# A change to a kernel

A Trainium2 kernel in raw Bass. Each change is traced through the code before it is run; then its result is given, and at the end why.

## The inputs

From the reference program:

~~~python
D_MODEL = 1024
BATCH = 1
SEQ = 256
DEPTH = 2
MIX_WIDTH = D_MODEL
HEAD_DIM = 64
ATTN_WIDTH = D_MODEL // 2
N_Q_HEADS = ATTN_WIDTH // HEAD_DIM
N_KV_HEADS = N_Q_HEADS // 4
KV_WIDTH = N_KV_HEADS * HEAD_DIM
WINDOW = 128
BLOCK = 128
ROPE_THETA = 500000.0
ROPE_DIM = HEAD_DIM // 4
CONV_WIDTH = D_MODEL // 4
CONV_K = 3
POOL_WIDTH = D_MODEL // 4
POOL_WINDOWS = (2, 4, 8, 16)
POOL_GROUP = POOL_WIDTH // len(POOL_WINDOWS)
IN_WIDTH = ATTN_WIDTH + 2 * KV_WIDTH + 3 * CONV_WIDTH + POOL_WIDTH
IN_SPLITS = (ATTN_WIDTH,
             ATTN_WIDTH + KV_WIDTH,
             ATTN_WIDTH + 2 * KV_WIDTH,
             ATTN_WIDTH + 2 * KV_WIDTH + CONV_WIDTH,
             ATTN_WIDTH + 2 * KV_WIDTH + 2 * CONV_WIDTH,
             ATTN_WIDTH + 2 * KV_WIDTH + 3 * CONV_WIDTH)
PEER_HEADS = 8
PEER_NKEYS = 128
PEER_EXPERTS = PEER_NKEYS * PEER_NKEYS
PEER_QDIM = 256
PEER_TOPK = 16
PEER_CHUNK = 128
EPS = 1e-6
MASK_VALUE = -1e30
RMS_EPS = 1e-6
Q_BLOCK = 128
def setup_inputs(seed=0):
    out = dict(first_inputs(seed))
    for name, value in second_inputs(seed + 1).items():
        if name != "x":
            out[name + "_2"] = value
    return out
def setup_inputs(seed=0):
    import zlib
    import numpy as np
    out = dict(_drawn_inputs(seed))
    spreads = {}
    factors = {'norm1_g': 3.192,
     'norm2_g': 20.043,
     'q_norm_g': 8.0,
     'k_norm_g': 8.0,
     'attn_sink': 8.0,
     'mla_q_norm_2': 5.907,
     'mla_kv_norm_2': 2.963,
     'pool_scale': 2.942,
     'rel_bias_2': 3.349,
     'norm_mix_post_2': 6.021,
     'norm_mlp_pre_2': 5.667,
     'norm_mlp_post_2': 6.268,
     'diff_lambda_2': 6.849,
     'diff_subln_2': 8.0}
    for name, (base, spread) in spreads.items():
        noise = np.random.default_rng([zlib.crc32(name.encode()), seed]).standard_normal(out[name].shape)
        drawn = base * np.exp(spread * noise) if base else spread * noise
        out[name] = __import__('jax').numpy.asarray(drawn.astype(out[name].dtype))
    for name, factor in factors.items():
        out[name] = (out[name] * factor).astype(out[name].dtype)
    return out
~~~

## The kernel

This version passes the check below. Parts that the changes do not touch are left out, as marked.

~~~python
from contextlib import ExitStack
import numpy as np
import concourse.bass as bass
from concourse import mybir
F32 = mybir.dt.float32
F32R = mybir.dt.float32r
I32 = mybir.dt.int32
U32 = mybir.dt.uint32
ALU = mybir.AluOpType
ACT = mybir.ActivationFunctionType
X = mybir.AxisListType.X
P = 128
D = 1024
S = 256
T = S // P
KD = D // P
DEPTH = 2
# ... lines 18 to 23 left out
NKEYS = 128
PLACES = 2
# ... lines 26 to 36 left out
BUCKETS = 32
# ... lines 38 to 47 left out
        self.at, self.per, self.base = {}, {}, {}
# ... lines 49 to 69 left out
class Signal:
    def __init__(self, sem, a=0, b=0, step=1, primed=0):
        self.sem, self.step, self.primed = sem, step, primed
        self.per = {"a": a, "b": b}
        self.base = {"a": 0, "b": DEPTH * a}
    def at(self, block, l, k):
        return self.sem, (self.base[block] + l * self.per[block] + k) * self.step + self.primed
    def two_before(self, block, l, k):
        return self.sem, self.base[block] + l * self.per[block] + k
class Region:
    def __init__(self, tensor, start=0):
        self.t, self.at = tensor, start
    def take(self, *shape):
        n = int(np.prod(shape))
        v = self.t[:, self.at:self.at + n]
        self.at += n
        if len(shape) == 2:
            v = v.rearrange("p (a b) -> p a b", a=shape[0])
        elif len(shape) == 3:
            v = v.rearrange("p (a b c) -> p a b c", a=shape[0], b=shape[1])
        elif len(shape) == 4:
            v = v.rearrange("p (a b c d) -> p a b c d", a=shape[0], b=shape[1], c=shape[2])
        return v
# ... lines 93 to 138 left out
def two_blocks(nc, io, out):
    ctx = ExitStack()
    with ctx:
        def sem(name):
            return ctx.enter_context(nc.semaphore(name))
        def sb(name, shape, dt=F32):
            return ctx.enter_context(nc.sbuf_tensor(name, shape, dt))
        acc = ctx.enter_context(nc.psum_tensor("acc", [P, 2, 4, S], F32))
        prob_ps = ctx.enter_context(nc.psum_tensor("prob_ps", [P, 2, 512], F32))
        turn_ps = ctx.enter_context(nc.psum_tensor("turn_ps", [P, 2, 512], F32))
# ... lines 149 to 158 left out
        v_hi = Signal(sem("v_hi"), a=NKEYS)
        v_lo = Signal(sem("v_lo"), a=NKEYS)
# ... lines 161 to 179 left out
        pairs_ready = Signal(sem("pairs_ready"), a=2)
        gated_rows = Signal(sem("gated_rows"), a=S // TOKG)
# ... lines 182 to 188 stand in the diff
        gelu_done = Signal(sem("gelu_done"), a=NKEYS)
        wt_ready = Signal(sem("wt_ready"), a=NKEYS)
        v_used = Signal(sem("v_used"), a=NKEYS)
        u_in = [Signal(sem(f"u_in{q}"), a=NKEYS // PLACES, step=16) for q in range(PLACES)]
        v_in = [Signal(sem(f"v_in{q}"), a=NKEYS // PLACES, step=16) for q in range(PLACES)]
# ... lines 194 to 203 left out
        t5_in = sem("t5_in")
        t5_row = sem("t5_row")
        t5_kept = sem("t5_kept")
        t5_out = sem("t5_out")
# ... lines 208 to 213 stand in the diff
        ident = sb("ident", [P, P])
        iota = sb("iota", [P, P])
        small = sb("small", [P, 1024])
        with ExitStack() as first:
            arena, slab, hT = (first.enter_context(nc.sbuf_tensor(n, shape, F32)) for n, shape in
                               (("arena", [P, ARENA]), ("slab", [P, 2, 4096]), ("hT", [P, KD, S])))
        with ExitStack() as second:
            def half(name, shape, dt=F32R):
                return second.enter_context(nc.sbuf_tensor(name, shape, dt))
            half("beside_gates", [P, NKEYS * S + D + 2 * S], F32)
            hTr = half("hTr", [P, 2, KD, S])
            wtr = half("wtr", [P, 2, 2, S])
            half("beside_experts", [P, 4096], F32)
            utr = half("utr", [P, 2, 2, D])
            vr = half("vr", [P, 2, D])
        expert_u = slab[:, 0, 0:2 * D].rearrange("p (q d) -> p q d", q=PLACES)
        expert_v = slab[:, 0, 2 * D:4 * D].rearrange("p (q d) -> p q d", q=PLACES)
        sr = Region(small)
# ... lines 232 to 310 left out
        bias = rd.take(8, T, S)
        causal = rd.take(T, S)
# ... lines 313 to 318 left out
        g_at = rd.at
        gates = rd.take(T, NB * D)
        uT_at = g_at
        q_at = rd.at
# ... lines 323 to 325 left out
        brT = Region(arena, q_at).take(12, S)
# ... lines 327 to 329 left out
        relu_b = Region(arena, rd.at - 2048).take(2, 4, S)
# ... lines 331 to 334 left out
        assert rd.at <= ARENA, rd.at
        with ExitStack() as third:
            def place(name, *shape, dt=F32R):
                return third.enter_context(nc.sbuf_tensor(name, [P, *shape], dt))
            place("beside_weights", qk_at, dt=F32)
            w_hi01 = place("w_hi01", 2, 2048)
            hm_hi_r = place("hm_hi_r", KD, S)
            place("beside_tokens", uT_at - qk_at - 6144, dt=F32)
            uTr = place("uTr", 2, FF // P, S)
            place("beside_relu", hi_at - uT_at - 2 * (FF // P) * S, dt=F32)
            w_hi2 = place("w_hi2", 2048)
            place("beside_high", ARENA - hi_at - 2048, dt=F32)
            slab_lo = place("slab_lo", 2, 4096)
# ... lines 348 to 365 stand in the diff
                            k=lambda hh: kT[64 * hh:64 * hh + 64, :],
                            v=lambda hh, kt: z[:, kt, 640 + 64 * hh:704 + 64 * hh], dv=64,
                            scale=HD ** -0.5, mask=lambda hh: window)
            if g < 4:
                return dict(q=lambda hh, t: dqT[64 * hh:64 * hh + 64, g, t * P:t * P + P],
                            k=lambda hh: dkT[64 * hh:64 * hh + 64, g, :],
                            v=lambda hh, kt: dv[:, kt, g * P:g * P + P], dv=128,
                            scale=HD ** -0.5, mask=lambda hh: bias[:, g])
            if g < 6:
                h0 = 2 * (g - 4)
                return dict(q=lambda hh, t: mqT[:, h0 + hh, t * P:t * P + P],
                            k=lambda hh: mkT[:, h0 + hh, :],
                            v=lambda hh, kt: mv[:, kt, (h0 + hh) * P:(h0 + hh) * P + P], dv=128,
                            scale=128 ** -0.5, mask=lambda hh: bias[:, DH + h0 + hh])
            h0 = 2 * (g - 6)
            return dict(q=lambda hh, t: qmT[0:LQ, h0 + hh, t * P:t * P + P],
                        k=lambda hh: kmT[0:LQ, h0 + hh, :],
                        v=lambda hh, kt: kv[:, kt, (h0 + hh) * 128 + NOPE:(h0 + hh) * 128 + 128], dv=64,
                        scale=LQ ** -0.5, mask=lambda hh: causal)
# ... lines 385 to 402 left out
            sp.sem_inc(passed["sp"], 1)
# ... lines 404 to 406 left out
        def packed(block, l, name, n=4096, k=None, width=512):
            src = io[f"pack_{block}"][l][:, PACK_AT[block][name]:PACK_AT[block][name] + n]
# ... lines 409 to 414 left out
        def slabs_a(sp, l):
            for i, name in enumerate(SLABS["a"]):
                wait_slab_free(sp, "a", l, i)
                if name == "in3":
                    halves = packed("a", l, name, n=2048, k=KD, width=256)
# ... lines 420 to 426 stand in the diff
            for q in range(PLACES):
# ... lines 428 to 434 stand in the diff
                sp.wait_ge(*v_lo.at("a", l, i - 1))
                sp.sem_inc(passed["sp"], 1)
                sp.dma_start(expert_v[:, q], v[i]).then_inc(v_in[q].sem, 16)
            next_u(2, 0)
            with sp.Fori(0, NKEYS // 2 - 2) as it:
                for q in range(2):
                    next_u(it * 2 + (3 + q), (3 + q) % 2)
                    next_v(it * 2 + (2 + q), q)
            next_u(NKEYS - 1, 1)
            next_v(NKEYS - 2, 0)
            next_v(NKEYS - 1, 1)
        def mlp_raw(name, where=slab):
            ks = KD if name.startswith("up") else 4
            v = where[:, slabs.buf("b", name), :]
            return lambda h: v[:, 2048 * h:2048 * h + 2048].rearrange("p (k n) -> p k n", k=ks)
        def mlp_source(name, l):
            src = io["pack_b"][l][:, PACK_AT["b"][name]:PACK_AT["b"][name] + 4096]
            return lambda h: src[:, 2048 * h:2048 * h + 2048]
        def mlp_high(u):
            return w_hi[u % 3].rearrange("p (k n) -> p k n", k=KD if u < 16 else 4)
        def mlp_operand(u, part):
            return mlp_high(u) if part == 0 else mlp_raw(MLP[u // 2], slab_lo)(u % 2)
        def slabs_b(sp, l):
            for i, name in enumerate(SLABS["b"]):
                if name in MLP[2:]:
                    sp.wait_ge(*mlp_half.at("b", l, MLP.index(name) - 1))
                    sp.sem_inc(passed["sp"], 1)
                else:
                    wait_slab_free(sp, "b", l, i)
                if name == "misc":
                    halves = packed("b", l, name, n=KD * 416, k=KD, width=416)
# ... lines 466 to 480 left out
        block_ = ctx.enter_context(nc.Block())
# ... lines 482 to 488 stand in the diff
            with sp.Fori(0, DEPTH) as l:
# ... lines 490 to 492 left out
                sp.sem_inc(passed["sp"], 1)
            sp.wait_ge(*layer_done.at("b", DEPTH - 1, 1))
# ... lines 495 to 497 left out
        def _(pe):
            def matmul_nat(dst, lhs, w, n):
                for t in range(T):
                    for k in range(KD):
                        ins = pe.matmul(dst[:, t, 0:n], lhs[:, k, t * P:t * P + P], w(k),
                                        start=(k == 0), stop=(k == KD - 1))
                return ins
            def w8(block, name):
                v = slab_at(name, block).rearrange("p (k n) -> p k n", k=KD)
                return lambda k, a=0, n=512: v[:, k, a:a + n]
            def gemm_nat(block, l, use, name=None, a=0, n=512, lhs=None):
# ... lines 509 to 512 left out
                dst = acc_nat(accs.buf(block, use))
# ... lines 514 to 548 left out
            def turn_probs(block, l, g):
                p = sm_of(block)[:, g % 2]
                pe.wait_ge(*p_ready.at(block, l, g + 1))
                for i in range(2):
                    use = f"pt{g}_{i}"
                    pe.wait_ge(*probs.free_at(block, l, use))
                    for u in range(2):
                        for kt in range(2):
                            ins = pe.transpose(prob_ps[:, probs.buf(block, use), (2 * u + kt) * P:(2 * u + kt + 1) * P],
                                               p[:, 2 * i + u, kt * P:kt * P + P], ident[:])
                    ins.then_inc(probs.full_sem(block, use), 1)
            def values(block, l, g):
# ... lines 561 to 565 left out
                for hh in range(2):
                    pe.wait_ge(*probs.emptied_at(block, l, f"pt{g}_{hh}"))
                    for t in range(T):
                        for kt in range(2):
                            u = 2 * hh + t
                            ins = pe.matmul(turn_ps[:, b, u * P:u * P + d["dv"]], pt[:, u, kt, :], d["v"](hh, kt),
# ... lines 572 to 574 left out
            for r in (accs, turns, probs):
                for f in r.free:
# ... lines 577 to 583 stand in the diff
                    w = w8("a", use)
                    pe.wait_ge(*slabs.full_at("a", l, use))
                    pe.wait_ge(*accs.free_at("a", l, use))
                    for k in range(KD):
                        ins = pe.matmul(acc_nat(accs.buf("a", use))[:, 0, :], cbc[:, k, :], w(k),
                                        start=(k == 0), stop=(k == KD - 1))
# ... lines 590 to 600 left out
                for t in range(T):
                    for k in range(KD):
                        pe.matmul(acc[:, b, t, :], hT[:, k, t * P:t * P + P], w(k, 0, 256),
                                  start=(k == 0), stop=(k == KD - 1))
                for j in range(2):
                    ins = columns_T(acc[:, b, 2 + j, :], w, hT, 256 + j * P)
# ... lines 607 to 658 left out
                def route(c):
# ... lines 660 to 662 left out
                    for t in range(T):
                        for j in range(4):
                            ins = pe.matmul(acc[:, b, 2 * t + j // 2, (j % 2) * P:(j % 2) * P + P],
                                            pqT[:, c % 2, j, t * P:t * P + P], keysT[:, j % 2, :],
                                            start=True, stop=True)
                    ins.then_inc(accs.full_sem("a", f"s{c}"), 1)
# ... lines 669 to 674 stand in the diff
                turn("a", l, "pairs1", [pairs[:, 2, t, :] for t in range(T)])
                with pe.Fori(0, S // TOKG // STEP) as it:
                    for j in range(STEP):
                        n = it * STEP + j
# ... lines 679 to 681 left out
                        for q in range(TOKG):
                            ins = pe.matmul(prob_ps[:, j % 2, q * P:q * P + P], rows[:, j % 2, 1, q, :], rows[:, j % 2, 0, q, :],
                                            start=True, stop=True)
                        ins.then_inc(gates_full.sem, 1)
# ... lines 686 to 701 stand in the diff
                    if not (isinstance(i, int) and i < 2):
                        pe.wait_ge(*gelu_done.at("a", l, i - 1))
                    for k in range(KD):
                        for n, (uh, hh) in enumerate(HALVES):
                            ins = pe.matmul(prob_ps[:, m % 2, 0:S], utr[:, m % 2, uh, k * P:k * P + P], hTr[:, hh, k, :],
                                            start=(k == 0 and n == 0), stop=(k == KD - 1 and n == 2))
                    ins.then_inc(am_full.sem, 1)
                def combine(i, m, first=False, last=False):
# ... lines 710 to 717 left out
                    if last:
                        ins.then_inc(y_full.sem, 1)
# ... lines 720 to 739 stand in the diff
                combine(NKEYS - 2, 2)
# ... lines 741 to 757 stand in the diff
                wait_turned("b", l, "h_2", "h_3")
                gemm_T("b", l, "dq")
# ... lines 760 to 902 left out
        def keep_turned(eng, block, l, use, dst, rows=P, n=512):
# ... lines 904 to 907 left out
            copy(eng, dst, src).then_inc(turns.free_sem(block, use), 1)
        def copy(eng, dst, src):
            return eng.copy(dst, src) if eng is nc.scalar else eng.tensor_copy(dst, src)
        def keep_probs(eng, block, l, g, i):
# ... lines 912 to 914 left out
            copy(eng, dst, prob_ps[:, probs.buf(block, use), :]).then_inc(probs.free_sem(block, use), 1)
        @block_.scalar
        def _(act):
            act = nc.scalar
            def load(sem, dst, src):
                act.dma_start(dst, src).then_inc(sem, 16)
            def wide(row, n):
                return row.unsqueeze(0).broadcast_to([P, n])
            def keep_acc(block, l, use, *pairs):
                act.wait_ge(*accs.full_at(block, l, use))
                for dst, src in pairs[:-1]:
                    act.copy(dst, src)
                act.copy(*pairs[-1]).then_inc(accs.free_sem(block, use), 1)
            def nat(block, use, n=512):
                return acc_nat(accs.buf(block, use), n)
            def whole(block, use):
                return acc[:, accs.buf(block, use)]
            def exps(block, l, g):
# ... lines 933 to 936 left out
                for u in range(4):
                    ins = act.activation(s[:, g % 2, u], s[:, g % 2, u], ACT.Exp, bias=nm[:, g % 2, u:u + 1],
                                         accum_out=den[:, g % 2, u:u + 1])
                ins.then_inc(p_ready.sem, 1)
            load(consts_in, ident[:], io["k_ident"])
            load(consts_in, iota[:], io["k_iota"])
            with nc.allow_non_contiguous_dma(reason="a vector with one element a partition"):
                load(consts_in, posi.bitcast(I32), io["positions"][0].rearrange("(t p) -> p t", p=P))
                load(consts_in, posi2.bitcast(I32), io["positions_2"][0].rearrange("(t p) -> p t", p=P))
                load(consts_in, cT, io["c"][0].rearrange("(k p) -> p k", p=P))
            load(consts_in, freqs, wide(io["k_freqs"], 24))
            load(consts_in, neghalf, wide(io["k_neghalf"], 32))
            act.wait_ge(consts_in, 16 * N_CONSTS)
            act.activation(csg, cT, ACT.Exp, scale=-1.0).then_inc(c_exp, 1)
            act.wait_ge(angle_ready, 1)
            act.activation(sinA.rearrange("p t e -> p (t e)"), redu[:, 0:16], ACT.Sin)
# ... lines 953 to 959 stand in the diff
                load(pr, gain2, wide(io["norm2_g"][l], D))
                load(pr, qg, wide(io["q_norm_g"][l], HD))
                load(pr, kg, wide(io["k_norm_g"][l], HD))
                load(pr, sinks, wide(io["attn_sink"][l], 8))
                with nc.allow_non_contiguous_dma(reason="a vector with one element a partition"):
                    for k in range(3):
                        load(pr, conv_w[:, :, k], io["conv_w"][l][k].rearrange("(c p) -> p c", p=P))
                    load(pr, pool_s, io["pool_scale"][l].rearrange("(c p) -> p c", p=P))
                pw = io["pool_w"][l].rearrange("(a b) c e -> b c a e", b=2)
                for b in range(2):
                    load(pr, pool_wt[64 * b:64 * b + 64], pw[b])
                load(pr, keys0, io["peer_keys"][l].rearrange("f k d -> k f d"))
                load(pr, window, io["k_window"])
                load(pr, pool_m.rearrange("p t g s -> p (t g s)"), io["k_pool"])
# ... lines 974 to 1001 left out
                    keep_acc("a", l, f"wq{c}", (pqT[:, c % 2], whole("a", f"wq{c}")))
# ... lines 1003 to 1026 stand in the diff
                        act.wait_ge(*wt_ready.at("a", l, i - 1))
                    act.activation(ga[:, m % 2, :], prob_ps[:, m % 2, 0:S], ACT.Gelu).then_inc(gelu_done.sem, 1)
                def v_high(i, m, place):
                    act.wait_ge(*v_in[m % 2].at("a", l, place + 1))
# ... lines 1031 to 1063 stand in the diff
                for dst, name in ((wpost, "norm_mix_post_2"), (wmpre, "norm_mlp_pre_2"),
                                  (wmpost, "norm_mlp_post_2")):
                    load(pr, dst, wide(io[name][l], D))
                load(pr, subln, wide(io["diff_subln_2"][l], P))
                load(pr, cqg, wide(io["mla_q_norm_2"][l], QR))
                load(pr, ckvg, wide(io["mla_kv_norm_2"][l], KVR))
                load(pr, dlam.rearrange("p a e -> p (a e)"), wide(io["diff_lambda_2"][l].rearrange("a e -> (a e)"), 4 * HD))
                load(pr, lamc, wide(io["k_lam"][l], 2))
# ... lines 1072 to 1130 left out
                def slab_high(i):
                    act.wait_ge(*slabs.full_at("b", l, MLP[i]))
                    for u in (2 * i, 2 * i + 1):
# ... lines 1134 to 1141 left out
                        act.copy(mlp_high(u), mlp_raw(MLP[i])(u % 2)).then_inc(mlp_hi.sem, 1)
                slab_high(0)
                for g in range(4):
                    act.wait_ge(*turns.full_at("b", l, f"hm_{g}"))
                    act.copy(hm_r[0][:, 2 * g:2 * g + 2].rearrange("p k s -> p (k s)"),
                             turn_ps[:, turns.buf("b", f"hm_{g}"), :]).then_inc(hm_hi.sem, 1)
# ... lines 1148 to 1160 left out
        def _(pool):
            def inverse_roots(block, l, k, n):
# ... lines 1163 to 1169 stand in the diff
                nc.gpsimd.sem_inc(passed["pool"], 1)
                with nc.gpsimd.Fori(0, S // TOKG // STEP) as it:
                    nc.gpsimd.tensor_copy(second_keys, pairsT[:, 1, bass.ds(it * (STEP * TOKG), STEP * TOKG)])
                    nc.gpsimd.drain()
                    for j in range(STEP):
                        n = it * STEP + j
# ... lines 1176 to 1183 left out
            with nc.gpsimd.Fori(0, DEPTH) as l:
# ... lines 1185 to 1187 left out
        def _(dve_):
            dve = nc.vector
            def mean_squares(rows, scratch, n, at=0):
                for t in range(T):
                    ins = dve.tensor_tensor_reduce(scratch[:, t], rows[:, t], rows[:, t], 1.0 / n, EPS, ALU.mult,
                                                   ALU.add, var[:, at + t:at + t + 1])
# ... lines 1194 to 1206 left out
            def modulated(block, l, k, gain, shift):
                scaled(block, l, k, hn, x, gain)
                dve.drain()
                dve.tensor_tensor(hn[:, :, :], hn[:, :, :], spread(shift, 1, T), ALU.add).then_inc(h_ready.sem, 1)
# ... lines 1211 to 1220 left out
            def masked(block, l, g):
# ... lines 1222 to 1232 left out
                if block == "a":
# ... lines 1234 to 1239 left out
                    dve.tensor_tensor(es2, nm2, sink, ALU.add).then_inc(sm_ready.sem, 1)
# ... lines 1241 to 1276 left out
            dve.tensor_scalar(csg, csg, 1.0, None, ALU.add)
# ... lines 1278 to 1287 left out
            dve.tensor_scalar(turnsN, ang, 1.0 / (2 * np.pi), None, ALU.mult)
            dve.drain()
            dve.tensor_scalar(turnsN, turnsN, ROUND_MAGIC, None, ALU.add)
            dve.drain()
            dve.tensor_scalar(turnsN, turnsN, ROUND_MAGIC, None, ALU.subtract)
            dve.drain()
            for part in (TWO_PI_HI, TWO_PI_MID, TWO_PI_LO):
                dve.scalar_tensor_tensor(ang, turnsN, -part, ang, ALU.mult, ALU.add)
# ... lines 1296 to 1300 left out
            dve.tensor_tensor(absr, absr, redu, ALU.min)
            dve.drain()
# ... lines 1303 to 1309 stand in the diff
                for i in range(12):
                    use = f"ada{i}"
                    dve.wait_ge(*accs.full_at("a", l, use))
                    m = mod[:, i // 2, (i % 2) * 512:(i % 2) * 512 + 512]
                    dve.tensor_tensor(m, acc_nat(accs.buf("a", use))[:, 0, :], m, ALU.add)\
# ... lines 1315 to 1317 left out
                for gain, sc in ((gain1, mod[:, 1]), (gain2, mod[:, 4])):
                    dve.scalar_tensor_tensor(gain, sc, 1.0, gain, ALU.add, ALU.mult)
# ... lines 1320 to 1370 left out
                mean_squares(x, hn, D).then_inc(var_ready.sem, 1)
# ... lines 1372 to 1434 left out
                dve.tensor_tensor(hTr[:, 1], hT[:], hTr[:, 0].bitcast(F32), ALU.subtract).then_inc(htr_lo.sem, 1)
                dve.wait_ge(*top_exp.at("a", l, 1))
                dve.tensor_reduce(dsum, gflat, X, ALU.add)
# ... lines 1438 to 1445 left out
                with dve.Fori(0, S // TOKG // STEP) as it:
                    dve.tensor_copy(turn_keys, pairsT[:, :, bass.ds(it * (STEP * TOKG), STEP * TOKG)])
                    dve.drain()
                    for j in range(STEP):
                        n = it * STEP + j
# ... lines 1451 to 1457 left out
                                          ALU.is_equal).then_inc(gated_rows.sem, 1)
                    dve.drain()
# ... lines 1460 to 1467 stand in the diff
                    g = ga[:, m % 2, :]
                    dve.tensor_tensor(g, g, row, ALU.mult)
# ... lines 1470 to 1472 left out
                    dve.tensor_tensor(wtr[:, m % 2, 1], g, wtr[:, m % 2, 0].bitcast(F32), ALU.subtract)\
                        .then_inc(wt_ready.sem, 1)
                def v_low(i, m):
                    dve.wait_ge(*v_hi.at("a", l, i + 1))
                    dve.tensor_tensor(vr[:, 1], expert_v[:, m % 2], vr[:, 0].bitcast(F32), ALU.subtract)\
# ... lines 1478 to 1483 left out
                with dve.Fori(0, NKEYS // 4 - 1) as it:
                    for j in range(4):
                        i = it * 4 + (3 + j)
# ... lines 1487 to 1489 left out
                weighted(NKEYS - 1, 3)
                v_low(NKEYS - 1, 3)
                dve.wait_ge(*y_full.at("a", l, 1))
                yflat = y_ps.rearrange("p t n s -> p t (n s)")
                dve.tensor_tensor(hn[:, :, :], yflat, spread(gate2, 1, T), ALU.mult)
# ... lines 1495 to 1508 stand in the diff
                scaled("b", l, 1, bn, x, wpre).then_inc(h_ready.sem, 1)
                for g in (1, 3):
# ... lines 1511 to 1516 left out
                dve.tensor_reduce(ldot, prod, X, ALU.add).then_inc(lam_dot.sem, 1)
                dve.tensor_scalar(subln, subln, lamc[:, 1:2], None, ALU.mult)
                dve.wait_ge(*lam_exp.at("b", l, 1))
# ... lines 1520 to 1525 stand in the diff
                    masked("b", l, g + 1)
# ... lines 1527 to 1626 left out
                mean_squares(x, bn, D).then_inc(var_ready.sem, 1)
                scaled("b", l, 5, bn, x, wmpre).then_inc(h_ready.sem, 1)
                def slab_low(i):
                    for u in (2 * i, 2 * i + 1):
                        dve.wait_ge(*mlp_hi.at("b", l, u + 1))
                        dve.tensor_tensor(mlp_operand(u, 1), mlp_raw(MLP[i])(u % 2), mlp_high(u).bitcast(F32),
                                          ALU.subtract).then_inc(mlp_lo.sem, 1)
# ... lines 1634 to 1639 left out
                for i in range(16):
                    if i < 15:
                        slab_low(i + 1)
                    if i < 8:
# ... lines 1644 to 1650 left out
                        dve.tensor_tensor(ul, r, uh.bitcast(F32), ALU.subtract).then_inc(u_ready.sem, 1)
# ... lines 1652 to 1655 left out
def constants():
    tok = np.arange(S)
    rel = tok[:, None] - tok[None, :]
    def tiles(m):
        return np.ascontiguousarray(m.reshape(T, P, S).transpose(1, 0, 2)).astype(np.float32)
    pool = np.zeros((S, 4, S), np.float32)
# ... lines 1662 to 1666 left out
    n = np.arange(S)
    nf = np.maximum(n, 1).astype(np.float32)
    large = 16 + (np.log(nf / np.float32(16)) / np.float32(np.log(64.0)) * np.float32(16)).astype(np.int32)
    bucket = np.where(n < 16, n, np.minimum(large, BUCKETS - 1))
    onehot = np.zeros((BUCKETS, 512), np.float32)
    for r in range(511):
        onehot[bucket[max(255 - r, 0)], r] = 1.0
    lam = [0.8 - 0.6 * np.exp(-0.3 * l) for l in range(DEPTH)]
    return {
        "k_ident": np.eye(P, dtype=np.float32),
        "k_flip": np.ascontiguousarray(np.eye(P, dtype=np.float32)[::-1]),
        "k_iota": np.broadcast_to(np.arange(P, dtype=np.float32), (P, P)).copy(),
        "k_window": tiles(np.where(np.abs(rel) <= 128, 0.0, NEG)),
        "k_causal": tiles(np.where(rel >= 0, 0.0, NEG)),
        "k_pool": np.ascontiguousarray(pool.reshape(T, P, 4 * S).transpose(1, 0, 2)).reshape(P, T * 4 * S),
        "k_onehot": onehot,
        "k_freqs": np.concatenate([500000.0 ** (-np.arange(0, 16, 2) / 16), 10000.0 ** (-np.arange(16) * 2.0 / 32)]).astype(np.float32),
# ... lines 1684 to 1689 stand in the diff
        parts = []
        for name in SLABS["a"]:
# ... lines 1692 to 1694 left out
        out.append(np.concatenate(parts, axis=1))
    return np.stack(out)
def folded(w):
    return w.reshape(-1, P, w.shape[1]).transpose(1, 0, 2).reshape(P, -1)
def pack_b(w):
    cols = {"dq": 0, "dk": 512, "dv": 1024, "mq": 1536, "mk": 2048, "mv": 2560, "misc": 3072}
    out = []
    for l in range(DEPTH):
# ... lines 1703 to 1722 left out
        out.append(np.concatenate(parts, axis=1))
    return np.stack(out)
PACKED_A = ("w_ada", "w_in", "w_out", "peer_wq")
PACKED_B = ("w_in_2", "mla_w_uq_2", "mla_w_ukv_2", "w_branch_2", "w_out_2", "w_up_2", "w_down_2")
def kernel(**inputs):
    import concourse.bacc as bacc
# ... lines 1729 to 1734 stand in the diff
        a = np.ascontiguousarray(a)
        arrays[f"in_{name}"] = a
        io[name] = nc.dram_tensor(f"in_{name}", a.shape, mybir.dt.from_np(a.dtype), kind="ExternalInput").ap()
    out = nc.dram_tensor("out_x", (1, S, D), F32, kind="ExternalOutput").ap()
    two_blocks(nc, io, out)
    r = run_bass_kernel_spmd(nc, [arrays], core_ids=[0])
    return r.results[0]["out_x"]
~~~

## The check

Each version is built for the chip and then run in the instruction-level simulator with its race detector on. The run must end, and the outputs must be finite and agree with the reference within bounds. A version can fail by a data race, a semaphore race, a deadlock, NaN or inf, wrong values, a read of memory that it has not written, or a refusal by the build. The simulator fills memory that was never written with NaN and refuses most reads of bytes that still belong to an earlier tile.

## Change 1, to the kernel above

~~~diff
--- before.py
+++ after.py
@@ -182,7 +182,6 @@
         plain_rows = Signal(sem("plain_rows"), a=S // TOKG)
         gates_full = Signal(sem("gates_full"), a=S // TOKG, primed=2)
         gates_kept = Signal(sem("gates_kept"), a=S // TOKG, primed=2)
-        ut_full = Signal(sem("ut_full"), a=NKEYS)
         ut_act = Signal(sem("ut_act"), a=NKEYS)
         ut_dve = Signal(sem("ut_dve"), a=NKEYS)
         am_full = Signal(sem("am_full"), a=NKEYS)
@@ -208,6 +207,8 @@
         t5_skew = sem("t5_skew")
         t5_flip = sem("t5_flip")
         t5_done = sem("t5_done")
+        t5_saved = sem("t5_saved")
+        bias_in = sem("bias_in")
         stored = sem("stored")
         passed = {e: sem(f"passed_{e}") for e in ("sp", "pe", "dve", "pool")}
         x = sb("x", [P, T, D])
@@ -348,18 +349,20 @@
             hm_lo_r = place("hm_lo_r", KD, S)
         w_hi = [w_hi01[:, 0], w_hi01[:, 1], w_hi2[:]]
         hm_r = [hm_hi_r, hm_lo_r]
-        skewed = Region(arena, q_at).take(8, T, S)
-        flip = Region(arena, g_at).take(P)
-        onehot = Region(arena, g_at + 128).take(512)
-        relb = Region(arena, g_at + 640).take(8)
-        t5row = Region(arena, g_at + 704).take(512)
+        r5 = Region(arena)
+        skewed = r5.take(8, T, S)
+        flip = r5.take(P)
+        onehot = r5.take(512)
+        relb = r5.take(8)
+        t5row = r5.take(512)
+        causal_a = r5.take(T * S)
+        assert r5.at <= 8192
         t5_dram = nc.dram_tensor("t5_rows", [8, 512], F32).ap()
+        bias_dram = nc.dram_tensor("bias_rows", [P, 8 * T * S], F32).ap()
         def qpair(t, j):
             return z[:, t, j * P:j * P + P]
         def acc_nat(b, n=512):
             return acc[:, b].rearrange("p (t x) s -> p t (x s)", t=2)[:, :, 0:n]
-        def t5_bank(h):
-            return acc[:, h % 2, 0:2].rearrange("p x s -> p (x s)")
         def group(block, g):
             if block == "a":
                 return dict(q=lambda hh, t: qT[64 * hh:64 * hh + 64, g, t * P:t * P + P],
@@ -420,7 +423,7 @@
                 else:
                     halves = packed("a", l, name)
                 load_halves(sp, "a", name, halves)
-            u = io["peer_u"][l].rearrange("(n p) d -> n p d", p=P)
+            u = io["peer_u"][l]
             v = io["peer_v"][l].rearrange("(n p) d -> n p d", p=P)
             sp.wait_ge(*accs.full_at("a", l, "wq2"))
             sp.sem_inc(passed["sp"], 1)
@@ -428,7 +431,7 @@
                 sp.dma_start(expert_u[:, q], u[q]).then_inc(u_in[q].sem, 16)
                 sp.dma_start(expert_v[:, q], v[q]).then_inc(v_in[q].sem, 16)
             def next_u(i, q):
-                sp.wait_ge(*ut_full.at("a", l, i - 1))
+                sp.wait_ge(*ut_dve.at("a", l, i - 1))
                 sp.sem_inc(passed["sp"], 1)
                 sp.dma_start(expert_u[:, q], u[i]).then_inc(u_in[q].sem, 16)
             def next_v(i, q):
@@ -482,7 +485,7 @@
         @block_.sync
         def _(sp):
             sp.dma_start(x[:], io["x"][0].rearrange("(t p) d -> p t d", p=P)).then_inc(x_in, 16)
-            with sp.Fori(0, DEPTH) as l:
+            for l in range(DEPTH):
                 slabs_a(sp, l)
                 sp.wait_ge(*v_used.at("a", l, NKEYS))
                 sp.sem_inc(passed["sp"], 1)
@@ -577,7 +580,7 @@
                     pe.sem_inc(f, 1)
             pe.sem_inc(gates_full.sem, 2)
             pe.sem_inc(gates_kept.sem, 2)
-            with pe.Fori(0, DEPTH) as l:
+            for l in range(DEPTH):
                 pe.wait_ge(*c_ready.at("a", l, 1))
                 for i in range(12):
                     use = f"ada{i}"
@@ -669,6 +672,20 @@
                 for c in range(4):
                     gemm_T("a", l, f"wq{c}")
                     route(c)
+                    if l == 0 and c == 0:
+                        pe.wait_ge(t5_in, 64)
+                        pe.matmul(prob_ps[0:8, 0, :], relb[0:BUCKETS, :], onehot[0:BUCKETS, :], start=True, stop=True)\
+                            .then_inc(t5_row, 1)
+                if l == 0:
+                    pe.wait_ge(t5_skew, 16 * 16)
+                    pe.wait_ge(t5_kept, 1)
+                    for h in range(8):
+                        if h >= 2:
+                            pe.wait_ge(t5_done, h - 1)
+                        pe.matmul(prob_ps[:, h % 2, :], flip, skewed[:, h].rearrange("p t s -> p (t s)"),
+                                  start=True, stop=False)
+                        pe.matmul(prob_ps[:, h % 2, :], ident[:], causal_a, start=False, stop=True).then_inc(t5_flip, 1)
+                    pe.wait_ge(t5_done, 8)
                 pe.wait_ge(*pairs_ready.at("a", l, 1))
                 turn("a", l, "pairs0", [pairs[:, i, t, :] for i in range(2) for t in range(T)])
                 pe.wait_ge(*pairs_ready.at("a", l, 2))
@@ -686,16 +703,6 @@
                 pe.wait_ge(*gates_kept.at("a", l, S // TOKG))
                 pe.wait_ge(*accs.emptied_at("a", l, "s3"))
                 wait_turned("a", l, "pairs0", "pairs1")
-                def turn_u(i, m):
-                    u = expert_u[:, m % 2]
-                    pe.wait_ge(*u_in[m % 2].at("a", l, i // 2 + 1 if isinstance(i, int) else loop_var[0] * 2 + (3 + m // 2)))
-                    if not (isinstance(i, int) and i == 0):
-                        pe.wait_ge(*ut_act.at("a", l, i))
-                        pe.wait_ge(*ut_dve.at("a", l, i))
-                    for k in range(KD):
-                        ins = pe.transpose(turn_ps[:, k // 4, (k % 4) * P:(k % 4 + 1) * P], u[:, k * P:k * P + P], ident[:])
-                    ins.then_inc(ut_full.sem, 1)
-                loop_var = [None]
                 def activations(i, m):
                     pe.wait_ge(*ut_act.at("a", l, i + 1))
                     pe.wait_ge(*ut_dve.at("a", l, i + 1))
@@ -720,20 +727,14 @@
                     else:
                         ins.then_inc(v_used.sem, 1)
                 pe.wait_ge(*htr_lo.at("a", l, 1))
-                turn_u(0, 0)
-                turn_u(1, 1)
                 activations(0, 0)
-                turn_u(2, 2)
                 activations(1, 1)
                 combine(0, 0, first=True)
-                turn_u(3, 3)
                 activations(2, 2)
                 combine(1, 1)
                 with pe.Fori(0, NKEYS // 4 - 1) as it:
-                    loop_var[0] = it
                     for j in range(4):
                         i = it * 4 + (3 + j)
-                        turn_u(i + 1, (4 + j) % 4)
                         activations(i, (3 + j) % 4)
                         combine(i - 1, (2 + j) % 4)
                 activations(NKEYS - 1, 3)
@@ -741,17 +742,6 @@
                 combine(NKEYS - 1, 3, last=True)
                 pe.drain().then_inc(v_used.sem, 1)
                 pe.wait_ge(*layer_done.at("a", l, 1))
-            pe.wait_ge(t5_in, 64)
-            pe.matmul(acc_nat(0)[0:8, 0, :], relb[0:BUCKETS, :], onehot[0:BUCKETS, :], start=True, stop=True)\
-                .then_inc(t5_row, 1)
-            pe.wait_ge(t5_skew, 16 * 16)
-            pe.wait_ge(t5_kept, 1)
-            for h in range(8):
-                if h >= 2:
-                    pe.wait_ge(t5_done, h - 1)
-                pe.matmul(t5_bank(h), flip, skewed[:, h].rearrange("p t s -> p (t s)"), start=True, stop=True)\
-                    .then_inc(t5_flip, 1)
-            pe.wait_ge(t5_done, 8)
             with pe.Fori(0, DEPTH) as l:
                 pe.wait_ge(*h_ready.at("b", l, 1))
                 turn_rows("b", l, "h_", bn)
@@ -953,7 +943,7 @@
             act.activation(sinB.rearrange("p t e -> p (t e)"), redu[:, 16:48], ACT.Sin)
             act.activation(cosA.rearrange("p t e -> p (t e)"), absr[:, 0:16], ACT.Sin)
             act.activation(cosB.rearrange("p t e -> p (t e)"), absr[:, 16:48], ACT.Sin).then_inc(trig_done, 1)
-            with act.Fori(0, DEPTH) as l:
+            for l in range(DEPTH):
                 pr = params.sem
                 load(mod_bias.sem, mod.rearrange("p a d -> p (a d)"), wide(io["b_ada"][l], 6 * D))
                 load(pr, gain1, wide(io["norm1_g"][l], D))
@@ -1003,24 +993,50 @@
                 def s_kept(c):
                     src = whole("a", f"s{c}").rearrange("p (t x) s -> p t (x s)", t=2)
                     keep_acc("a", l, f"s{c}", (scores[:, :, 4 * c:4 * c + 4].rearrange("p t b k -> p t (b k)"), src))
+                if l == 0:
+                    load(t5_in, onehot[0:BUCKETS, :], io["k_onehot"])
+                    load(t5_in, relb[0:BUCKETS, :], io["rel_bias_2"])
+                    load(t5_in, flip, io["k_flip"])
+                    load(t5_in, causal_a, io["k_causal"].rearrange("p t s -> p (t s)"))
                 for c in range(4):
                     wq_kept(c)
                     s_kept(c)
+                    if l == 0 and c == 0:
+                        act.wait_ge(t5_row, 1)
+                        act.copy(t5row[0:8, :], prob_ps[0:8, 0, :]).then_inc(t5_kept, 1)
+                        act.wait_ge(t5_kept, 1)
+                        load(t5_out, t5_dram, t5row[0:8, :])
+                    if l == 0 and c == 1:
+                        act.wait_ge(t5_out, 16)
+                        for h in range(8):
+                            for t in range(T):
+                                load(t5_skew, skewed[:, h, t, :],
+                                     bass.AP(t5_dram.tensor, h * 512 + (P if t == 0 else 0), [[1, P], [1, S]]))
+                if l == 0:
+                    for h in range(8):
+                        act.wait_ge(t5_flip, h + 1)
+                        act.copy(skewed[:, h].rearrange("p t s -> p (t s)"), prob_ps[:, h % 2, :]).then_inc(t5_done, 1)
+                    act.wait_ge(t5_done, 8)
+                    load(t5_saved, bias_dram, skewed.rearrange("p h t s -> p (h t s)"))
                 act.copy(hTr[:, 0], hT[:]).then_inc(htr_hi.sem, 1)
                 act.wait_ge(*top_ready.at("a", l, 1))
                 b2 = pairs[:, 2].rearrange("p t k -> p (t k)")
                 act.activation(b2, b2, ACT.Exp).then_inc(top_exp.sem, 1)
                 keep_turned(act, "a", l, "pairs0", pairsT[:, 0:2])
                 act.wait_ge(*turns.emptied_at("a", l, "pairs1"))
+                if l == 0:
+                    act.wait_ge(t5_saved, 16)
                 with act.Fori(0, S // TOKG // STEP) as it:
                     for j in range(STEP):
                         n = it * STEP + j
                         act.wait_ge(*gates_full.at("a", l, n + 1))
                         src = prob_ps[:, j % 2, :].rearrange("p (q e) -> p e q", q=TOKG)
                         act.copy(G[:, :, bass.ds(n * TOKG, TOKG)], src).then_inc(gates_kept.sem, 1)
-                def u_high(i, m):
-                    act.wait_ge(*ut_full.at("a", l, i + 1))
-                    act.copy(utr[:, m % 2, 0], turn_ps[:].rearrange("p b s -> p (b s)")).then_inc(ut_act.sem, 1)
+                def u_high(i, m, place):
+                    act.wait_ge(*u_in[m % 2].at("a", l, place + 1))
+                    if not (isinstance(i, int) and i < 2):
+                        act.wait_ge(*am_full.at("a", l, i - 1))
+                    act.copy(utr[:, m % 2, 0], expert_u[:, m % 2]).then_inc(ut_act.sem, 1)
                 def gelu(i, m):
                     act.wait_ge(*am_full.at("a", l, i + 1))
                     if not (isinstance(i, int) and i < 2):
@@ -1031,33 +1047,24 @@
                     if not (isinstance(i, int) and i == 0):
                         act.wait_ge(*v_used.at("a", l, i))
                     act.copy(vr[:, 0], expert_v[:, m % 2]).then_inc(v_hi.sem, 1)
-                u_high(0, 0)
+                u_high(0, 0, 0)
                 act.wait_ge(*htr_lo.at("a", l, 1))
                 for i in range(3):
-                    u_high(i + 1, i + 1)
+                    u_high(i + 1, i + 1, (i + 1) // 2)
                     gelu(i, i)
                     v_high(i, i, i // 2)
                 with act.Fori(0, NKEYS // 4 - 1) as it:
                     for j in range(4):
                         i = it * 4 + (3 + j)
-                        u_high(i + 1, j)
+                        u_high(i + 1, j, it * 2 + (4 + j) // 2)
                         gelu(i, (3 + j) % 4)
                         v_high(i, (3 + j) % 4, it * 2 + (3 + j) // 2)
                 gelu(NKEYS - 1, 3)
                 v_high(NKEYS - 1, 3, (NKEYS - 1) // 2)
                 act.wait_ge(*layer_done.at("a", l, 1))
-            load(t5_in, onehot[0:BUCKETS, :], io["k_onehot"])
-            load(t5_in, relb[0:BUCKETS, :], io["rel_bias_2"])
-            load(t5_in, flip, io["k_flip"])
-            load(t5_in, causal, io["k_causal"])
-            act.wait_ge(t5_kept, 1)
-            load(t5_out, t5_dram, t5row[0:8, :])
-            act.wait_ge(t5_out, 16)
-            for h in range(8):
-                for t in range(T):
-                    load(t5_skew, skewed[:, h, t, :],
-                         bass.AP(t5_dram.tensor, h * 512 + (P if t == 0 else 0), [[1, P], [1, S]]))
-            act.wait_ge(t5_done, 8)
+            act.wait_ge(t5_saved, 16)
+            load(bias_in, bias.rearrange("p h t s -> p (h t s)"), bias_dram)
+            load(bias_in, causal, io["k_causal"])
             with act.Fori(0, DEPTH) as l:
                 pr = params.sem
                 load(pre_gain.sem, wpre, wide(io["norm_mix_pre_2"][l], D))
@@ -1163,7 +1170,7 @@
                 nc.gpsimd.wait_ge(*var_ready.at(block, l, k))
                 nc.gpsimd.tensor_tensor(rstd[:, 0:n], var[:, 0:n], neghalf[:, 0:n], ALU.pow).then_inc(rstd_ready.sem, 1)
             nc.gpsimd.wait_ge(consts_in, 16 * N_CONSTS)
-            with nc.gpsimd.Fori(0, DEPTH) as l:
+            for l in range(DEPTH):
                 for k, n in enumerate((T, T * QKH, T)):
                     inverse_roots("a", l, k + 1, n)
                 nc.gpsimd.wait_ge(*turns.emptied_at("a", l, "pairs0"))
@@ -1303,7 +1310,7 @@
             dve.tensor_scalar(absr, absr, float(np.pi / 2), None, ALU.add).then_inc(angle_ready, 1)
             dve.wait_ge(trig_done, 1)
             dve.wait_ge(x_in, 16)
-            with dve.Fori(0, DEPTH) as l:
+            for l in range(DEPTH):
                 dve.tensor_copy(cbc, spread(cac, 2, P)).then_inc(c_ready.sem, 1)
                 mean_squares(x, hn, D).then_inc(var_ready.sem, 1)
                 dve.wait_ge(*mod_bias.at("a", l, 1))
@@ -1460,8 +1467,8 @@
                 dve.wait_ge(*gates_kept.at("a", l, S // TOKG))
                 def u_low(i, m):
                     dve.wait_ge(*ut_act.at("a", l, i + 1))
-                    dve.tensor_tensor(utr[:, m % 2, 1], turn_ps[:].rearrange("p b s -> p (b s)"),
-                                      utr[:, m % 2, 0].bitcast(F32), ALU.subtract).then_inc(ut_dve.sem, 1)
+                    dve.tensor_tensor(utr[:, m % 2, 1], expert_u[:, m % 2], utr[:, m % 2, 0].bitcast(F32),
+                                      ALU.subtract).then_inc(ut_dve.sem, 1)
                 def weighted(i, m):
                     dve.wait_ge(*gelu_done.at("a", l, i + 1))
                     row = G[:, i, :] if isinstance(i, int) else G[:, bass.ds(i, 1), :].rearrange("p a s -> p (a s)")
@@ -1495,14 +1502,6 @@
                 dve.drain()
                 dve.tensor_tensor(x[:], x[:], hn[:, :, :], ALU.add).then_inc(layer_done.sem, 1)
                 dve.drain()
-            dve.wait_ge(t5_in, 64)
-            dve.wait_ge(t5_row, 1)
-            dve.tensor_copy(t5row[0:8, :], acc_nat(0)[0:8, 0, :]).then_inc(t5_kept, 1)
-            for h in range(8):
-                dve.wait_ge(t5_flip, h + 1)
-                dve.tensor_tensor(bias[:, h].rearrange("p t s -> p (t s)"), t5_bank(h),
-                                  causal.rearrange("p t s -> p (t s)"), ALU.add).then_inc(t5_done, 1)
-            dve.drain()
             with dve.Fori(0, DEPTH) as l:
                 mean_squares(x, bn, D).then_inc(var_ready.sem, 1)
                 dve.wait_ge(*pre_gain.at("b", l, 1))
@@ -1520,6 +1519,7 @@
                 dve.tensor_tensor(neglam, lexp[:, 1:2], lexp[:, 0:1], ALU.subtract)
                 dve.drain()
                 dve.tensor_tensor(neglam, neglam, lamc[:, 0:1], ALU.subtract)
+                dve.wait_ge(bias_in, 32)
                 masked("b", l, 0)
                 for g in range(4):
                     sums("b", l, g)
@@ -1684,6 +1684,8 @@
         "k_neghalf": np.full(32, -0.5, np.float32),
         "k_lam": np.array([[v, 1.0 - v] for v in lam], np.float32),
     }
+def turned_blocks(u):
+    return u.reshape(DEPTH, NKEYS, NKEYS, KD, P).transpose(0, 1, 4, 3, 2).reshape(DEPTH, NKEYS, P, D)
 def pack_a(w):
     out = []
     for l in range(DEPTH):
@@ -1729,6 +1731,7 @@
     from concourse.bass_utils import run_bass_kernel_spmd
     nc = bacc.Bacc("TRN2", target_bir_lowering=False, num_devices=1)
     arrays, io = {}, {}
+    inputs["peer_u"] = turned_blocks(np.asarray(inputs["peer_u"]))
     inputs["pack_a"] = pack_a({n: np.asarray(inputs.pop(n)) for n in PACKED_A})
     inputs["pack_b"] = pack_b({n: np.asarray(inputs.pop(n)) for n in PACKED_B})
     for name, a in {**inputs, **constants()}.items():
~~~

### Trace

1. The hunks, in order.
   - Semaphores: `ut_full` goes; `t5_saved` and `bias_in` come.
   - T5 scratch moves to arena offset 0, with `causal_a` and DRAM `bias_rows`; `t5_bank` goes.
   - SP: `peer_u` is indexed by block; `next_u` waits on `ut_dve`.
   - SP, PE, ACT, Pool and DVE: block a's layer `Fori` becomes a Python `range`.
   - PE: T5 matmuls run in layer 0 on `prob_ps`; `turn_u` goes; the old T5 block before block b goes.
   - ACT: T5 loads, copies and save run in layer 0; `u_high` reads `expert_u`; `bias` is reloaded before block b.
   - DVE: `u_low` reads `expert_u`; its T5 block goes; `wait_ge(bias_in, 32)` is added.
   - Host: `turned_blocks` rearranges `peer_u`.

2. Host layout. The reshape gives (layer, n, expert, k, d); transpose (0,1,4,3,2) gives (layer, n, d, k, expert). Partition d, column k*128+expert holds u[expert, k*128+d]. The removed PE transpose put block k at `turn_ps[:, k // 4, (k % 4) * P]`, flat column k*128, with d on partitions. `utr[:, m % 2, uh, k * P:k * P + P]` reads the same bytes. `u[i]` is [128, 1024], matching `expert_u[:, q]`.

3. Are expert loads counted correctly? `u_high(0,0,0)` waits for `u_in[0]` count 1, `u_high(1,1,0)` for `u_in[1]` count 1, and `u_high(2,2,1)` and `u_high(3,3,1)` for count 2. In the loop at it=0, j=0, block 4 has place 2 and waits for count 3; j=3 is block 7, place 3, slot 1. At it=15, block 67 has place 30+3=33=67//2. The last trip, it=30, j=3, is block 127, place 63, count 64, the last of that slot in the layer. Every count matches.

4. Can SP overwrite `expert_u` too soon? `next_u(2,0)` waits for `ut_dve` 1, so `u_low(0)` is complete, and it started after `ut_act` 1, which means `u_high(0)` finished. At it=0, `next_u(3,1)` waits for 2, and block 127 waits for 126, meaning `u_low(125)`, the slot's previous user. One load is in flight per slot semaphore, so the shared count of 16 is not ambiguous. The block-0 and block-1 loads keep their `wq2` wait, and layer 1 is behind SP's `v_used` wait.

5. Can ACT or DVE overwrite `utr` under PE? `u_high(2)` waits for `am_full` 1, activation 0. `u_high(67)` waits for 66, activation 65. `u_high(127)` waits for 126, activation 125. Each is the previous user of the slot. `u_low(i)` follows `ut_act` i+1 and inherits this. PE waits for both halves through `ut_act` and `ut_dve`.

6. Does deleting `turn_u` lose an ordering at the first write? The allocations put `utr` beside `beside_experts`, likely over slab half 1, which may hold the last query weights. ACT reaches `u_high(0)` only after `wq_kept(3)`, whose `accs.full_at` wait follows the completed `wq3` gemm. For layer 1 ACT also waits for `layer_done`. The `htr_lo` wait remains before `v_high`, which protects the area likely shared with `hT`.

7. Is there a cycle? ACT: u_high 0, 1, gelu 0, v_high 0, u_high 2 (activation 0), gelu 1, v_high 1, u_high 3 (activation 1), gelu 2. PE: activations 0 and 1, combine 0, activation 2, combine 1, activation 3. Activation 2 needs `u_high(2)` and the low part; neither needs combine 1. In the loop `u_high(4)` needs activation 2, already before activation 3 on PE. Part of DVE's order is left out, but its printed waits are unchanged. No cycle appears.

8. T5 chain in layer 0. ACT issues four loads, then keeps `wq0` and `s0`. PE waits for `t5_in` 64, all four, and writes `prob_ps[0:8, 0, :]`: 512 fp32, one bank. ACT waits for `t5_row` 1, copies, waits for `t5_kept` 1, and stores. After `s1` it waits for `t5_out` 16 and issues 16 skew loads; PE waits for 256. PE reaches that wait after four routes; ACT issues skew loads before `wq_kept(2)`, so neither blocks the other.

9. Is `prob_ps` free? `values` waits for `probs.emptied_at` for both halves of each group, so PE has seen ACT or DVE evacuate both banks. Head 0 reuses bank 0 after `t5_kept`; head 1 uses bank 1; head 2 waits for `t5_done` 1, head 7 for 6, each the head two earlier. `pe.wait_ge(t5_done, 8)` precedes the gate matmuls. The new DVE work never touches these banks.

10. Are the two new matmuls legal and correct? Flip with `start=True` clears the bank's bits, as the Trainium skill's PSUM page describes, and identity times `causal_a` with `start=False` adds at the same elements. Operands are SBUF fp32 and the output is one bank. Zero times the finite `NEG` is zero, so the sum is bias plus mask, as the removed DVE add formed. The `t5_flip` increment is on the second matmul; the TensorE page says matmuls complete in program order, so ACT's overwrite of `skewed[:, h]` follows both reads.

11. Bytes and ownership: 4096+128+512+8+512+512 = 5768 floats, below 8192. Every read is loaded first: 32 rows of `onehot` and `relb`, 8 of `t5row`, 128 of the rest. This arena range overlaps gates by the `beside_gates` reservation, but ACT waits for `t5_saved` 16 before its first `G` copy. Which block-a tensors sit there during routing is in left-out lines 232–310; no printed line shows a conflict.

12. Saving and reloading. ACT waits for its own `t5_done` 8 before the DMA to `bias_rows`. Before the reload it has passed the last `layer_done` and waits for `t5_saved` 16, closing both the DRAM dependence and reuse of the arena. `bias` and `causal` loads total 32 on `bias_in`; DVE waits for the full 32 before `masked("b", l, 0)`. In layer 1 the count is still 32, and the tensors are kept. The removed DVE drain has its neighbour: the drain after `layer_done` still stands before block b reads `x`.

13. Python layer loops give integer `l`; `at` computes 0 or `per` as the register form did. Inner loops keep dynamic `i`, so the `isinstance` tests skip waits only for literal first blocks. Pool's removed loop wrapper changes no semaphore count. Two semaphores replace one; the total cannot be formed here.

14. The riskiest access is T5 scratch over the low arena; its printed later overlap with `G` is closed by `act.wait_ge(t5_saved, 16)`. The earlier tenant is unseen. Slot reuse in `utr` closes through `am_full`, and the bias read through `bias_in`. No fault follows from the printed lines, so the forecast is a pass, with the unseen arena layout as the remaining doubt.

Verdict before the run: it passes the check (chance of passing: 77 in 100).

### Result

The version passed the check. It also gave the right result on a Trainium2 chip.

## Why change 1 passed

A near version failed with a data race:

~~~text
RaceCondition: Single-core race (core 0)
WRITE(arena) without proper synchronization with prior op READ(arena) that updates t5_saved to 16, but this WRITE only waited on t5_saved >= 0. The prior op is SDMA packets on HWDGE queue of Activation (qActDynamicHW) engines 0,1,2,3,4,5,6,7,8,9,10,11,12,13,14,15 (#43 on engine 0).
Prior Instruction I-5618 : ACT DMACopy wait:S[t5_done]>=8 out=[dt.float32@bias_rows_set:[[4096, 128], [1, 4096]]] in=[dt.float32@arena_set:[[39424, 128], [1, 4096]]] queue=qActDynamicHW mode=Copy oob_is_err=True cce_op=AluOpType.bypass single_packet=False ant_dge_precooked=True  update:S[t5_saved]+=16
[cut]
~~~

From that version to this one:

~~~diff
--- before.py
+++ after.py
@@ -1025,4 +1025,6 @@
                 keep_turned(act, "a", l, "pairs0", pairsT[:, 0:2])
                 act.wait_ge(*turns.emptied_at("a", l, "pairs1"))
+                if l == 0:
+                    act.wait_ge(t5_saved, 16)
                 with act.Fori(0, S // TOKG // STEP) as it:
                     for j in range(STEP):
~~~

The easiest place to break is the save of the biases. ACT issues `load(t5_saved, bias_dram, skewed.rearrange(...))`, a DMA that reads 8 × 2 × 256 = 4096 floats a partition of `arena`, then goes on to copy gates into `G`.

Now `r5 = Region(arena)` puts `skewed` at offset 0, in the part the second layout reserves as `beside_gates`. The line that keeps the save whole is `act.wait_ge(t5_saved, 16)` under `if l == 0`, ahead of the gate loop.

The near version lacks only those two lines. Its message names the prior read, I-5618: from `arena`, 4096 elements by 128 partitions, into `bias_rows`, waiting on `t5_done` 8 and raising `t5_saved` to 16. The later write had waited on `t5_saved >= 0`. The message as printed does not name that writer; it is likely ACT's `act.copy(G[...], src)`. The later wait before the `bias_in` loads comes too late for it.

The deciding rule is on the Trainium skill's DMA page: only the full completion increment shows the transfer done. `t5_done` 8 shows that `skewed` is filled, not that the DMA has read it, and ACT running on after issuing the DMA proves nothing either. The simulator passed this version, and the separate chip run gave the right result. The near version on a chip: not run.

The trace in hindsight. The forecast was right. Step 11 decided it, with step 12: it saw the T5 scratch under the gates and named `t5_saved` 16 before the first `G` copy. The near run confirms that this exact wait is needed. Recounted: 4096+128+512+8+512+512 = 5768; block 127 has place 63 and count 64; `next_u` for 127 waits for 126; 16 skew loads give 256; two reloads give 32 on `bias_in`. Steps 6, 7, 11 and 13 leaned on left-out lines: the tenant beside `utr`, part of DVE's order, the block-a tenants of the low arena, and the semaphore total. The pass shows that none of these fails the check.

To carry over. When a change adds a DMA that saves a scratch buffer lying under a later tensor, check that each compute write of the later tensor is ordered behind the DMA's completion, as here by a wait for its full completion count; a wait showing that the buffer was filled, or one placed after that write and before the reload, does not cover it.
